# A change to a kernel

A Trainium2 kernel in Tile. Each change is traced through the code before it is run; then its result is given, and at the end why.

## The inputs

From the reference program:

~~~python
D_MODEL = 1024
BATCH = 1
SEQ = 512
DEPTH = 1
GRID_W = 64
CTX_LEN = 256
H_RET = 4
RET_DK = 128
RET_DV = 128
RET_W = H_RET * RET_DV
H_GDN = 4
GDN_DK = 128
GDN_DV = 128
GDN_W = H_GDN * GDN_DV
SHORT_CONV = 3
CHUNK = 128
ROPE_BASE = 10000.0
N_STATE = 2 * RET_W + 2 * GDN_W + 4 * H_GDN
N_QUERY = 2 * RET_W + 2 * GDN_W + 2 * D_MODEL
N_IN = N_STATE + N_QUERY
N_EXPERTS = 64
TOP_K = 8
N_GROUPS = 8
TOPK_GROUPS = 4
D_EXPERT = 256
D_SHARED = 256
ROUTED_SCALE = 2.5
EXPERT_BLOCK = 128
EPS = 1e-6
D_MIX = D_MODEL
CONV_CH = D_MIX // 2
CONV_WIDTH = 31
N_HEADS = 8
HEAD_DIM = (D_MIX - CONV_CH) // N_HEADS
ATTN_W = N_HEADS * HEAD_DIM
NA_ROWS = 8
NA_COLS = 16
QB_W = 16
KB_W = 32
N_EXPERTS_2 = 16
D_EXPERT_2 = 2048
EC_FACTOR = 2
N_MOD = 6
NEG_INF = -1e30
W_IN_COLS = 2 * CONV_CH + 3 * ATTN_W
_drawn_inputs = setup_inputs
def setup_inputs(seed=0):
    out = dict(first_inputs(seed))
    for name, value in second_inputs(seed + 1).items():
        if name != "x":
            out[name + "_2"] = value
    return out
def setup_inputs(seed=0):
    import zlib
    import numpy as np
    out = dict(_drawn_inputs(seed))
    spreads = {}
    factors = {'norm_mix_post': 3.65,
     'norm_ffn_post': 5.486,
     'ret_gn_w': 4.362,
     'gdn_norm_w': 4.1,
     'ctx_2': 3.268,
     'b_mod_2': 4.5,
     'norm_mix_g_2': 8.0,
     'conv_b_2': 8.0,
     'conv_ln_g_2': 8.0,
     'conv_ln_b_2': 8.0,
     'rpb_2': 8.0,
     'norm_ffn_g_2': 8.0}
    for name, (base, spread) in spreads.items():
        noise = np.random.default_rng([zlib.crc32(name.encode()), seed]).standard_normal(out[name].shape)
        drawn = base * np.exp(spread * noise) if base else spread * noise
        out[name] = jnp.asarray(drawn.astype(out[name].dtype))
    for name, factor in factors.items():
        out[name] = (out[name] * factor).astype(out[name].dtype)
    return out
~~~

## The kernel

This version passes the check below. Parts that the changes do not touch are left out, as marked.

~~~python
import itertools
from contextlib import ExitStack
from types import SimpleNamespace
import numpy as np
import concourse.bass as bass
import concourse.tile as tile
from concourse import mybir
from concourse._compat import with_exitstack
F32 = mybir.dt.float32
F32R = mybir.dt.float32r
BF = mybir.dt.bfloat16
I32 = mybir.dt.int32
U32 = mybir.dt.uint32
AF = mybir.ActivationFunctionType
OP = mybir.AluOpType
AX = mybir.AxisListType
PSUM = bass.MemoryType.PSUM
DRAM = bass.MemoryType.DRAM
P = 128
D = 1024
ND = 8
NX = 512
NC_ = 256
NT = 768
EPS = 1e-6
DK = 128
RSQ_DK = DK ** -0.5
NE, FE, CAP, XB = 64, 256, 128, 96
FIRST = 4
FALLING = ((1, 192), (3, 128), (4, 104), (4, 96), (4, 88), (4, 80), (4, 76), (8, 72), (8, 64), (8, 56), (8, 48), (4, 40))
RANKED = [CAP] * FIRST + [c for n, c in FALLING for _ in range(n)]
HALF = (NE - FIRST - 1) // 2
RANK = list(range(FIRST + 1)) + [x for i in range(HALF) for x in (FIRST + 1 + i, NE - 1 - i)] + [FIRST + 1 + HALF]
ROOM = [RANKED[r] for r in RANK]
NARROW = 64
BLOCKS = [(r, lo, min(c - lo, CAP)) for r, c in enumerate(ROOM) for lo in range(0, c, CAP)]
NB, NS = len(BLOCKS), NX // CAP
C_ID, C_UI, C_LI, C_US, C_LS, C_ONE, C_IOTA = range(7)
N_SQ = 7
O_POS = N_SQ * 128
O_NM = O_POS + 8
O_LS8 = O_NM
O_TOK = O_LS8 + 64
O_ROOM = O_TOK + 4
O_RANK = O_ROOM + 64
O_END = O_RANK + 64
O_COS, O_SIN, O_DF, O_DB = 0, 4 * 64, 4 * 64 + 4 * 128, 4 * 64 + 5 * 128
def make_consts():
    p = np.arange(128)[:, None]
    f = np.arange(128)[None, :]
    sq = np.zeros((N_SQ, 128, 128), np.float32)
    sq[C_ID] = p == f
    sq[C_UI] = p <= f
    sq[C_LI] = p >= f
    sq[C_US] = p < f
    sq[C_LS] = p > f
    sq[C_ONE] = 1.0
    sq[C_IOTA] = f + 0 * p
    tok = np.arange(NX)
    inv = (10000.0 ** (-np.arange(32, dtype=np.float32) / np.float32(32))).astype(np.float32)
    ang = np.concatenate([(tok // 64).astype(np.float32)[:, None] * inv,
                          (tok % 64).astype(np.float32)[:, None] * inv], axis=-1)
    cos = np.cos(ang).astype(np.float32).reshape(4, 128, 64).transpose(1, 0, 2).reshape(128, 256)
    sin = np.sin(ang).astype(np.float32)
    sin = np.concatenate([-sin, sin], axis=-1).reshape(4, 128, 128).transpose(1, 0, 2).reshape(128, 512)
    i = np.arange(128, dtype=np.float32)
    pos = np.zeros((128, 8), np.float32)
    pos[:, 0] = 127 - i
    pos[:, 1] = i
    pos[:, 2] = i + 1
    pos[:, 3] = 128 - i
    pos[:, 4] = 128.0
    pos[:, 5] = i
    pos[:, 6] = [NE - e + (FIRST - e) * 2 ** 17 if e < FIRST else NE - e for e in range(128)]
    room = np.broadcast_to(np.array(ROOM + RANK, np.float32), (128, 2 * NE))
    ls8 = np.broadcast_to(np.tril(np.ones((8, 8), np.float32), -1).reshape(1, 64), (128, 64))
    tok = i[:, None] + 128.0 * np.arange(4, dtype=np.float32)[None]
    kept = np.concatenate([sq.transpose(1, 0, 2).reshape(128, N_SQ * 128), pos, ls8, tok, room], axis=1)
    first = np.concatenate([cos, sin, np.maximum(f - p, 0), np.maximum(p - f, 0)], axis=1)
    return kept.astype(np.float32), first.astype(np.float32)
R_C, R_CC, R_GMIX, R_GFFN, R_CONV, R_RGN, R_GGN = 0, 8, 16, 24, 32, 68, 72
R_C2, R_CC2, R_GMIX2, R_GFFN2, R_CB2, R_LNG, R_LNB = 76, 84, 92, 100, 108, 112, 116
NE2, FE2, CAP2 = 16, 2048, 64
BIG = float(1 << 20)
NW = 4
AHEAD, EARLY = 2, (2, 2, 3, 3)
W1, W2, W4, W5 = 5.5, 1.8, 6.0, 3.0
TAPS = 16
LOADS2, ORDER2 = 12, "vvvvbb"
BEFORE2, KEPT = 18, ("xt", "ct", "hxh", "hxl", "hch", "hcl", "ymh1", "yml1", "wmh1", "wml1", "mph", "mpl", "xr", "mix", "xg", "ey", "mob",
                     "hph", "hpl", "yc", "ya", "h4", "norm_final_g_2", "hid", "fin")
CW1, CW2 = 8.0, 8.0
IW = 4.0
CLASSES = (("z", 64, 12), ("s", 128, 24), ("u1", 256, 8), ("u2", 512, 12), ("u4", 1024, 12))
def slowly(steps, n):
    for _ in steps:
        for _ in range(n):
            yield
class K:
    def __init__(self, ctx, tc, a, out, dbg, stop):
        self.ctx, self.tc, self.a, self.out, self.dbg, self.stop = ctx, tc, a, out, dbg or {}, stop
        self.nc = tc.nc
        self.cp = ctx.enter_context(tc.tile_pool(name="cp", bufs=1))
        self.up = ctx.enter_context(tc.tile_pool(name="up", bufs=1))
        self.wpool, self.vpool = [ctx.enter_context(ExitStack()) for _ in range(2)]
        self.wp = self.wpool.enter_context(tc.tile_pool(name="wp", bufs=NW, side="right"))
        self.vp = self.vpool.enter_context(tc.tile_pool(name="vp", bufs=BEFORE2))
        self.before2 = True
        self.pp = ctx.enter_context(tc.tile_pool(name="pp", bufs=8, space=PSUM))
        self.dp = ctx.enter_context(tc.tile_pool(name="dp", bufs=1, space=DRAM))
        self.uid = 0
        self.chains, self.clock = [], 0.0
        self.w_lo = self.nc.gpsimd
    def nm(self, s):
        self.uid += 1
        return f"{s}_{self.uid}"
    @staticmethod
    def shaped(v, shape):
        if len(shape) == 2:
            return v.rearrange("p (a b) -> p a b", a=shape[0])
        if len(shape) == 3:
            return v.rearrange("p (a b c) -> p a b c", a=shape[0], b=shape[1])
        if len(shape) == 4:
            return v.rearrange("p (a b c d) -> p a b c d", a=shape[0], b=shape[1], c=shape[2])
        return v
    def ps(self, *shape):
        t = self.pp.tile([P, 512], F32, tag="b", name=self.nm("ps"))
        if not shape:
            return t
        return self.shaped(t[:, :int(np.prod(shape))], shape)
    def u(self, *shape, dt=F32, parts=P, name="u"):
        n = int(np.prod(shape))
        words = (n + 1) // 2 if dt == BF else n
        for tag, size, bufs in CLASSES:
            if words <= size:
                break
        else:
            raise ValueError(shape)
        words = size * (2 if dt == BF else 1)
        if tag == "u4" and name not in KEPT:
            assert self.before2
            t = self.vp.tile([P, words], dt, tag="v", name=self.nm(name))
        else:
            t = self.up.tile([P, words], dt, tag=tag, bufs=bufs, name=self.nm(name))
        return self.shaped(t[:parts, :n], shape)
    def wload(self, src):
        t = self.wp.tile([P, 2048], F32, tag="w", name=self.nm("w"))
        n = int(np.prod(src.shape[1:]))
        v = self.shaped(t[:, :n], tuple(src.shape[1:]))
        self.nc.sync.dma_start(v, src)
        return v
    def wrows(self, name, r0, n):
        return self.wload(self.a[name][r0:r0 + n * P].rearrange("(k p) f -> p k f", p=P))
    def wcols(self, name, c0, n):
        return self.wload(self.a[name][:, c0:c0 + n].rearrange("(k p) f -> p k f", p=P))
    def dump(self, name, ap, *idx):
        if name in self.dbg:
            d = self.dbg[name]
            self.nc.sync.dma_start(d[idx] if idx else d, ap)
    def rsqrt(self, x, n, name="rs"):
        nc = self.nc
        y, si, t = self.u(n, name=name), self.u(n, dt=I32, name="rqi"), self.u(n, name="rqu")
        nc.vector.tensor_scalar(si, x.bitcast(I32), 1, None, op0=OP.logical_shift_right)
        nc.vector.tensor_scalar(y.bitcast(I32), si, -1.0, float(0x5F3759DF), op0=OP.mult, op1=OP.add)
        nc.vector.tensor_mul(t, y, y)
        nc.vector.scalar_tensor_tensor(t, t, -0.5, x, op0=OP.mult, op1=OP.mult)
        nc.vector.scalar_tensor_tensor(y, t, 1.5, y, op0=OP.add, op1=OP.mult)
        nc.vector.tensor_mul(t, y, y)
        nc.vector.tensor_mul(t, t, x)
        c = self.u(n, name="rqc")
        nc.vector.tensor_scalar(c, t, 0.375, -1.25, op0=OP.mult, op1=OP.add)
        nc.vector.tensor_mul(c, c, t)
        nc.vector.scalar_tensor_tensor(y, c, 1.875, y, op0=OP.add, op1=OP.mult)
        return y
    def split(self, x, shape, lo=None, name="sp", tail=""):
        hi, low = [self.u(*shape, dt=F32R, name=name + c + tail) for c in "hl"]
        self.nc.scalar.copy(hi, x)
        (lo or self.nc.vector).tensor_sub(low, x, hi.bitcast(F32))
        return hi, low
# ... lines 180 to 304 left out
    def normed_T(self, tiles, A, B, name, perm=False):
# ... lines 306 to 315 left out
    def split_T(self, tiles, per, A, B, name, eng):
        nc, out = self.nc, []
        n = 1024 // per
        for i, big in enumerate(tiles):
            hi, lo = self.u(per, n, dt=F32R, name=name + "h"), self.u(per, n, dt=F32R, name=name + "l")
            for j in range(per):
                k = per * i + j
                nc.scalar.activation(hi[:, j], big[:, j], AF.Identity, scale=A[:, k:k + 1], bias=B[:, k:k + 1])
                eng.tensor_scalar(big[:, j], big[:, j], A[:, k:k + 1], B[:, k:k + 1], op0=OP.mult, op1=OP.add)
            eng.tensor_sub(lo, big, hi.bitcast(F32))
            out += [(hi[:, j], lo[:, j]) for j in range(per)]
# ... lines 327 to 343 left out
    def phase_a(self):
# ... lines 345 to 347 left out
        xt = [self.u(D, name="xt") for _ in range(4)]
        ct = [self.u(D, name="ct") for _ in range(2)]
        for t in range(2):
            nc.scalar.dma_start(ct[t], a["ctx"][t * P:(t + 1) * P])
        for t in range(4):
            nc.scalar.dma_start(xt[t], a["x"][t * P:(t + 1) * P])
# ... lines 354 to 356 left out
        self.start(self.rows_T(ct, hc, "hc", 5), self.rows_T(xt, hx, "hx", 4))
# ... lines 358 to 399 left out
    def w_stream(self, name, tiles, ahead, depth=1):
# ... lines 401 to 404 left out
        tiles = [(2048, "a")]
# ... lines 406 to 468 left out
        be, la, g, gl, eg, egl, et, neg = [new(n) for n in ("be", "la", "g", "gl", "eg", "egl", "et", "neg")]
# ... lines 470 to 472 left out
        nc.vector.tensor_scalar(be, be, 1.0, None, op0=OP.add)
# ... lines 474 to 520 left out
    def conv_silu(self, parts, ct):
        nc = self.nc
        taps = [self.col[:, R_CONV + 12 * i + ct:][:, :1] for i in range(3)]
# ... lines 524 to 692 left out
    def gdn_scan(self, g):
# ... lines 694 to 705 left out
        for step in range(6):
# ... lines 707 to 711 left out
            if step:
# ... lines 713 to 716 left out
                for i, (d, h) in enumerate(ch):
                    vp = self.u(P, name="vp")
                    nc.vector.scalar_tensor_tensor(vp, p1[:, i], col(self.neg, d, h), V[d, h], op0=OP.mult, op1=OP.add)
                    V[d, h] = vp
# ... lines 721 to 794 left out
    def gdn_inverse(self, g):
# ... lines 796 to 824 left out
        def part(Ls, nI, d, b0, out):
# ... lines 826 to 840 left out
            for i in range(nI):
                for m in range(2):
                    lo, hi = q(2 * m), q(2 * m + 1)
                    nc.tensor.matmul(p1[hi, i], L[lo, i, hi], Tc[lo, b0 + i], start=True, stop=True,
# ... lines 845 to 852 left out
            for i in range(nI):
                s = b0 + i
                for m in range(2):
                    lo, hi = q(2 * m), q(2 * m + 1)
                    if d == 1 or m == 0:
                        nc.tensor.matmul(p2[hi, i], Uc[hi, s], Pc[hi, i], start=True, stop=True,
                                         tile_position=(64 * m + 32, 64 * m + 32))
                    if d == 0 or m == 1:
                        nc.tensor.matmul(p2[lo, i], Pc[hi, i], Uc[hi, s], start=True, stop=True,
# ... lines 862 to 897 left out
        live = []
# ... lines 899 to 1031 left out
    def mix_out(self):
        nc = self.nc
        mT, parts = [self.u(2, NX, name="mT") for _ in range(4)], []
        raw = [[self.wrows(n, 256 * i, 2) for i in range(2)] for n in ("w_gdn_out", "w_ret_out")]
        for br in (1, 0):
# ... lines 1037 to 1041 left out
            for i, y in enumerate(self.yT[br]):
                hi, lo = self.split(y, (2, NX), name="ym", tail=str(br))
                ys += [(hi[:, j], lo[:, j]) for j in range(2)]
                ws += [self.split(raw[1 - br][i][:, j], (D,), nc.gpsimd, "wm", str(br)) for j in range(2)]
            for dt_ in range(8):
# ... lines 1047 to 1052 left out
                else:
# ... lines 1054 to 1058 left out
                    if dt_ % 2:
                        hi, lo = self.split(mT[dt_ // 2], (2, NX), name="mp")
                        parts += [(hi[:, j], lo[:, j]) for j in range(2)]
# ... lines 1062 to 1075 left out
    def square_split(self, raw, hf, wait):
        if hf == 0:
            self.wsq = [[], []]
        for w in raw:
            for _ in range(wait):
                yield
            hi, lo = self.split(w[:, :, hf * 512:hf * 512 + 512], (2, 512), self.nc.gpsimd, "wq")
            self.wsq[hf] += [(hi[:, j], lo[:, j]) for j in range(2)]
    def square_mm(self, x, raw, step):
        for hf in range(2):
            while len(self.wsq[hf]) < ND:
                self.tick()
            if hf == 0:
                self.start(self.square_split(raw, 1, 2))
# ... lines 1090 to 1100 left out
    def phase_b(self):
# ... lines 1102 to 1104 left out
        self.x1 = [self.u(D, name="xr") for _ in range(4)]
# ... lines 1106 to 1129 left out
        for p in range(n + 1):
# ... lines 1131 to 1142 left out
            while nl < (EARLY[p] if p < NS else min(NB, b + 1 + AHEAD)):
                r, lo, _ = BLOCKS[nl]
                if lo == 0:
# ... lines 1146 to 1157 left out
                    self.tick()
                self.ex_T(st[p + 1])
            if p > 0:
                self.ex_down(st.pop(p - 1))
            self.tick()
            if b == 8:
                self.start(slowly(self.over_plan(), 4))
            if p == n - 15:
                self.start(self.ctx2_rows())
            if p == n - 5:
                gb = self.load_bcast("norm_ffn_post")
                G = self.bcast_row(mcol[:, 40:48, 0], "G2")
                nc.gpsimd.tensor_mul(G, G, gb)
        wkv = [self.wcols("w_in_2", 1536 + 256 * i, 256) for i in range(2)]
        self.w_stream("w_in_2", [(c + 256 * i + P * j, "a") for i in range(2) for j in range(2) for c in (512, 0)] +
                      [(c + 256 * i, m) for i in range(2) for c, m in ((1024, "c"), (1536, "c"), (2048, "r"))], 3, 2)
        self.w_lo = nc.vector
        for i in range(2):
            self.w_fetch(i)
        self.overflow()
        ys, zs = [[self.u(D, name=n) for _ in range(4)] for n in ("moe", "mob")]
        for t in range(4):
            nc.sync.dma_start(ys[t], self.acc[0][t * P:(t + 1) * P])
            nc.sync.dma_start(zs[t], self.acc[1][t * P:(t + 1) * P])
        for i in range(2):
            for _ in self.w_split(i, 0):
                pass
        wkv += [self.wcols("w_in_2", 1536 + 256 * i, 256) for i in (2, 3)]
        for t in range(4):
            nc.vector.tensor_add(ys[t], ys[t], zs[t])
            self.dump("moe1", ys[t], slice(t * P, t * P + P))
        del zs
        self.x2 = self.x1
        self.hp = []
        self.start(self.to_mixer(ys, G))
        self.kv_done = False
        self.w_fetch(2)
        self.ctx2_kv(wkv)
        self.kv_done = True
        self.drain()
    def to_mixer(self, ys, G):
        nc, mcol = self.nc, self.mcol2
        st = []
        for p in range(2):
            ss = self.u(2, name="ss")
            for i in range(2):
                nc.scalar.activation(self.u(D, dt=BF, name="junk"), ys[2 * p + i], AF.Square, accum_out=ss[:, i:i + 1])
            st.append(ss)
        for p in range(2):
            nc.vector.tensor_scalar(st[p], st[p], 1.0 / D, EPS, op0=OP.mult, op1=OP.add)
            rs, ss = self.rsqrt(st[p], 2), self.u(2, name="ss")
            for i in range(2):
                y, x = ys[2 * p + i], self.x2[2 * p + i]
                nc.vector.scalar_tensor_tensor(y, y, rs[:, i:i + 1], G, op0=OP.mult, op1=OP.mult)
                nc.vector.tensor_add(x, x, y)
                self.dump("x2", x, slice((2 * p + i) * P, (2 * p + i) * P + P))
                nc.scalar.activation(self.u(D, dt=BF, name="junk"), x, AF.Square, accum_out=ss[:, i:i + 1])
            st[p] = ss
            yield
        for p in range(2):
            nc.vector.tensor_scalar(st[p], st[p], 1.0 / D, EPS, op0=OP.mult, op1=OP.add)
            rs = self.rsqrt(st[p], 2)
            for i in range(2):
                t = 2 * p + i
                if i:
                    nc.scalar.activation(ys[t], self.x2[t], AF.Copy, scale=rs[:, i:i + 1])
                else:
                    nc.vector.tensor_scalar(ys[t], self.x2[t], rs[:, i:i + 1], None, op0=OP.mult)
            yield
        while not self.kv_done:
            yield
        B, self.hp = mcol[:, 0:8, 0], []
        for k in range(ND):
            if k % 2 == 0:
                hi, lo = [self.u(2, NX, dt=F32R, name="hp" + c) for c in "hl"]
            pt, raw = self.ps(4, P), self.u(NX, name="hpr")
            self.transposes(pt, [x[:, k * P:(k + 1) * P] for x in ys])
            turned = lambda v: v.rearrange("p (m r c) -> p r m c", m=8, c=8)
            src = pt.rearrange("p t f -> p (t f)").rearrange("p (r m c) -> p r m c", m=8, c=8)
            nc.scalar.activation(turned(hi[:, k % 2]), src, AF.Identity, scale=self.A2x[:, k:k + 1], bias=B[:, k:k + 1])
            nc.vector.tensor_scalar(turned(raw), src, self.A2x[:, k:k + 1], B[:, k:k + 1], op0=OP.mult, op1=OP.add)
            nc.gpsimd.tensor_sub(lo[:, k % 2], raw, hi[:, k % 2].bitcast(F32))
            self.hp.append((hi[:, k % 2], lo[:, k % 2]))
    def to_experts(self, t, mixed):
        nc, x = self.nc, self.x1[t]
        ss = mixed[0]
        yield
        v = self.u(1, name="fv")
        nc.vector.tensor_add(v, ss[:, 0:1], ss[:, 1:2])
        nc.vector.tensor_scalar(v, v, 1.0 / D, EPS, op0=OP.mult, op1=OP.add)
        rs = self.rsqrt(v, 1)
        for hf in range(2):
            h = slice(hf * 512, hf * 512 + 512)
            nc.vector.scalar_tensor_tensor(x[:, h], mixed[1 + hf], rs, x[:, h], op0=OP.mult, op1=OP.add)
        xT = self.u(ND, P, name="x1T")
        yield from self.wait(W1)
        nc.scalar.activation(self.u(D, dt=BF, name="junk"), x, AF.Square, accum_out=self.sq1[t // 2][:, t % 2:t % 2 + 1])
        for i in range(2):
            pt = self.ps(4, P)
            self.transposes(pt, [x[:, k * P:(k + 1) * P] for k in range(4 * i, 4 * i + 4)])
            if i == 0:
                nc.scalar.copy(xT[:, 0:4], pt)
            else:
                nc.vector.tensor_copy(xT[:, 4:8], pt)
        self.xT1[t] = xT
    def rows_T(self, tiles, bigs, name, wait):
        nc, n = self.nc, len(tiles)
        per = 1024 // (n * P)
        ss = self.u(n, name="ss")
        for t, x in enumerate(tiles):
            nc.scalar.activation(self.u(D, dt=BF, name="junk"), x, AF.Square, accum_out=ss[:, t:t + 1])
            yield
        nc.vector.tensor_scalar(ss, ss, 1.0 / D, EPS, op0=OP.mult, op1=OP.add)
        rs = self.rsqrt(ss, n)
        for t, x in enumerate(tiles):
            nc.vector.tensor_scalar(x, x, rs[:, t:t + 1], None, op0=OP.mult)
        for _ in range(wait):
            yield
        for k in range(ND):
            if k % per == 0:
                bigs.append(self.u(per, n * P, name=name))
            pt = self.ps(n, P)
            self.transposes(pt, [x[:, k * P:(k + 1) * P] for x in tiles])
            nc.scalar.copy(bigs[-1][:, k % per], pt.rearrange("p t f -> p (t f)"))
            yield
    def route_setup(self):
        nc, cp, a = self.nc, self.cp, self.a
        self.wr = self.u(ND, NE, name="wr")
        nc.scalar.dma_start(self.wr, a["w_router"].rearrange("(k p) e -> p k e", p=P))
        shift = self.ps()[:, :NE]
        self.acc_mm(shift, [(self.mcol[:, 24 + k:25 + k, 0].to_broadcast([P, P]), self.wr[:, k]) for k in range(ND)])
        self.lsh = self.u(NE, name="lsh1")
        nc.scalar.copy(self.lsh, shift)
        nc.vector.tensor_mul(self.wr, self.wr, self.Af[:, :, None].to_broadcast([P, ND, NE]))
        self.rbias = self.u(NE, name="rbias")
        nc.scalar.dma_start(self.rbias, a["router_bias"].to_broadcast([P, NE]))
        mk = self.mk = self.u(2, P, dt=BF, name="mk")
        nc.vector.tensor_copy(mk[:, 0], self.sq(C_US))
        nc.vector.memset(mk[:, 1], 1.0)
        self.selb = self.u(4, NE, dt=BF, name="selb")
        self.pm, self.wts = self.u(4, NE, name="pm"), self.u(4, NE, name="wtsk")
        self.sconst = self.u(4, 3, dt=BF, name="sconst")
        nc.vector.tensor_copy(self.sconst[:, :, 0], self.pos[:, 5:6].to_broadcast([P, 4]))
        for t in range(4):
            nc.vector.memset(self.sconst[:, t, 1:2], float(P * t))
        nc.vector.memset(self.sconst[:, :, 2], 1.0)
        self.aux = self.u(4, NE, 3, dt=BF, name="aux")
        self.iota4 = self.sq(C_IOTA)[:, None, :].to_broadcast([P, 4, P])
        self.cnt = cp.tile([NE, 1], F32, name="cnt")
        rr = self.u(2, NE, parts=NE, name="room")
        nc.scalar.dma_start(rr, a["consts"][:NE, O_ROOM:].rearrange("p (r e) -> p r e", r=2))
        self.room, self.rank = rr[:, 0], rr[:, 1]
        self.routed, self.turn = 0, 0
        self.sorted, self.table = False, {}
    def route(self, t, Ar, Br):
        nc = self.nc
        while t + 1 not in self.xT1:
            yield
        sq = self.sq1[t // 2]
        nc.vector.tensor_scalar(sq, sq, 1.0 / D, EPS, op0=OP.mult, op1=OP.add)
        rs = self.rsqrt(sq, 2)
        yield from self.wait(W2)
        ps = self.ps(2, NE)
# ... lines 1321 to 1328 left out
        for i in range(2):
            mix = self.u(D, name="mix")
            if t < 2:
                nc.vector.scalar_tensor_tensor(mix, self.x1[t + i], rs[:, i:i + 1], Ar, op0=OP.mult, op1=OP.mult)
            else:
                nc.scalar.activation(mix, self.x1[t + i], AF.Copy, scale=rs[:, i:i + 1])
                nc.gpsimd.tensor_mul(mix, mix, Ar)
            nc.gpsimd.tensor_add(mix, mix, Br)
            nc.scalar.dma_start(self.h2d[(t + i) * P:(t + i + 1) * P], mix)
            self.dump("h2", mix, slice((t + i) * P, (t + i + 1) * P))
            self.mixes[t + i] = mix
# ... lines 1340 to 1370 left out
        pp = self.ps(2, NE)
# ... lines 1372 to 1379 left out
        nc.vector.scalar_tensor_tensor(pm, pp, 1.0, sel, op0=OP.add, op1=OP.mult)
# ... lines 1381 to 1431 left out
    def first(self, st):
        while self.routed < 4:
            yield
        self.xg = [self.u(D, name="xg") for _ in range(4)]
        for t in range(4):
            self.nc.gpsimd.memset(self.xg[t], 0.0)
            self.nc.scalar.dma_start(self.acc[1][t * P:(t + 1) * P], self.xg[t])
# ... lines 1439 to 1452 left out
    def ex_gather(self, b, table=None):
        c = CAP if table else BLOCKS[b][2]
        idx, sw = table or self.table[b]
        self.nc.gpsimd.indirect_dma_start(out=self.xg[b % 4][:c], out_offset=None, in_=self.h2d,
                                          in_offset=bass.IndirectOffsetOnAxis(ap=idx[:c], axis=0),
                                          bounds_check=NX - 1, oob_is_err=False)
        return {"xg": self.xg[b % 4], "idx": idx, "sw": sw, "c": c}
    def ex_T(self, s):
        nc, c = self.nc, s["c"]
        m = s["m"] = NARROW if c <= NARROW else c
        if "row" in s:
            while s["row"] not in self.mixes:
                self.tick()
            s["xg"] = self.mixes.pop(s["row"])
        xT = s["xT"] = self.u(ND, m, name="xT")
        per = 512 // P if m > NARROW else ND
        for h in range(ND // per):
            pt = self.ps(per, m)
            self.transposes(pt, [s["xg"][:m, (per * h + k) * P:(per * h + k + 1) * P] for k in range(per)], m)
# ... lines 1472 to 1504 left out
    def ex_down(self, s):
        nc, c, m = self.nc, s["c"], s["m"]
        y = self.u(D, name="ey")[:c]
# ... lines 1508 to 1626 left out
        nc.vector.tensor_copy(ei, ef)
        self.xkd = self.dp.tile([P, XB, 8], F32, name="xkd")
        self.xed = self.dp.tile([XB, 1], I32, name="eidd")
        nc.scalar.dma_start(self.xkd, xk)
        nc.scalar.dma_start(self.xed.rearrange("x o -> o x"), ei)
    def over_slots(self, k8):
        nc = self.nc
        aux, r = self.u(4, 1, 3, dt=BF, name="oaux"), self.u(4, 1, name="ores")
        self.w_parts(aux, k8[:, 4:8].rearrange("p (t o) -> p t o", o=1), r)
        G = self.u(4, P, dt=BF, name="G")
        nc.vector.tensor_tensor(G, self.iota4, k8[:, 0:4, None].to_broadcast([P, 4, P]), op=OP.is_equal)
        ps = self.ps(1, 6)
        self.slot_mm(ps[:, 0], G, aux[:, :, 0])
        return self.slot_cols(ps, 1)
    def overflow(self):
        nc, tc = self.nc, self.tc
        n = nc.values_load(self.nX, min_val=0, max_val=XB)
        with tc.For_i(0, n, 1) as x:
            k8 = self.u(8, name="k8")
            nc.sync.dma_start(k8, self.xkd[:, bass.ds(x, 1)].rearrange("p o t -> p (o t)"))
            cell = self.u(1, dt=I32, parts=1, name="cell")
            nc.sync.dma_start(cell, self.xed[bass.ds(x, 1)])
            wg, wu, wd = self.expert_loads(nc.sync.value_load(cell, min_val=0, max_val=NE - 1))
            idx, sw = self.over_slots(k8)
            s = self.ex_gather(0, (idx, sw))
            s["wd"] = wd
            self.ex_T(s)
            self.ex_gu(s, wg, 0)
            self.ex_gu(s, wu, 1)
            self.ex_hT(s)
            self.ex_down(s)
    def ctx2_rows(self):
        nc, a, cp = self.nc, self.a, self.cp
        ct = [self.u(D, name="ct2") for _ in range(2)]
        for t in range(2):
            nc.scalar.dma_start(ct[t], a["ctx_2"][t * P:(t + 1) * P])
        gm, mcol = self.col[:, R_GMIX2:R_GMIX2 + 8], self.mcol2
        self.A2x = self.mod_cols(gm, mcol, 1, 0, "x2")
        Ac = self.mod_cols(gm, mcol, 1, 1, "c2")
        crow = self.u(P, name="crow")
        nc.scalar.dma_start(crow, a["conv_rows"])
        yield from self.wait(CW1)
        rs = self.rms_stats(ct)
        for t in range(2):
            nc.gpsimd.tensor_scalar(ct[t], ct[t], rs[:, t:t + 1], None, op0=OP.mult)
        yield from self.wait(CW2)
        self.hc2 = self.feat_T(ct, Ac, mcol[:, 0:8, 1], "hc2")
        yield
        self.cw = cp.tile([P, P], F32, name="cw")
        pt = self.ps(1, P)
        self.transposes(pt, [crow])
        nc.scalar.copy(self.cw, pt[:, 0])
    def ctx2_kv(self, w):
        nc, hc = self.nc, self.hc2
        self.kc = self.u(4, NC_, name="kc")
        self.vc = self.u(2, 512, name="vc")
        for i in range(2):
            for j in range(2):
                ps = self.feat(w[i], j, hc, NC_)
                nc.scalar.copy(self.kc[:, 2 * i + j], ps)
        for i in range(2):
            for t in range(2):
                ps = self.ps()[:, :256]
                self.dense(ps, [(hc[k][:, t * P:(t + 1) * P], w[2 + i][:, k]) for k in range(ND)], 4)
                nc.scalar.copy(self.vc[:, t, 256 * i:256 * i + 256], ps)
    def phase_c(self):
        nc, a = self.nc, self.a
        mcol = self.mcol2
        h = self.hp
        ys, taps = self.conv_mixer(h)
        qkv, rest = self.attn_proj(h, itertools.islice(taps, TAPS))
        self.attention(qkv, rest, itertools.chain(taps, self.conv_tail(ys)))
    def conv_mixer(self, h):
        nc = self.nc
        hn = [[v.rearrange("p (m r c) -> p r m c", m=8, c=8) for v in x] for x in h]
        ys, taps = [], []
        for i in range(2):
            vs = []
            for j in range(2):
                pg, pa = self.feat3(self.w_next()[0], hn, NX), self.feat3(self.w_next()[0], hn, NX)
                th, v = self.u(NX, name="cth"), self.u(NX + 30, name="cv")
                nc.gpsimd.memset(v[:, 0:15], 0.0)
                nc.gpsimd.memset(v[:, 15 + NX:], 0.0)
                nc.scalar.activation(th, pg, AF.Tanh, scale=0.5)
                nc.vector.scalar_tensor_tensor(v[:, 15:15 + NX], th, 1.0, pa, op0=OP.add, op1=OP.mult)
                vs.append(v)
            ys.append(self.u(2, NX, name="cy"))
            taps.append(self.conv_taps(i, vs, ys[i]))
            if i == 0:
                for _ in taps[0]:
                    pass
        return ys, taps[1]
    def conv_taps(self, i, vs, y):
        nc = self.nc
        for k in range(31):
            for j in range(2):
                tap = self.cw[:, 4 * k + 2 * i + j:][:, :1]
                if k == 0:
                    nc.vector.tensor_scalar(y[:, j], vs[j][:, 0:NX], tap, None, op0=OP.mult)
                else:
                    nc.vector.scalar_tensor_tensor(y[:, j], vs[j][:, k:k + NX], tap, y[:, j], op0=OP.mult, op1=OP.add)
            yield
    def conv_tail(self, ys):
        nc = self.nc
        yt = [self.u(2, 512, name="yct") for _ in range(2)]
        for ct in range(4):
            y = ys[ct // 2][:, ct % 2]
            nc.scalar.activation(y, y, AF.Identity, scale=0.5, bias=self.col[:, R_CB2 + ct:R_CB2 + ct + 1])
            yield
            pt = self.ps(4, P)
            self.transposes(pt, [y[:, t * P:(t + 1) * P] for t in range(4)])
            yield
            for t in range(2):
                nc.vector.tensor_copy(yt[t][:, :, ct * P:(ct + 1) * P], pt[:, 2 * t:2 * t + 2])
            yield
        st, mv, ve = self.u(4, 6, name="cst"), self.u(4, 2, name="cmv"), self.u(4, name="cve")
        for t in range(4):
            x = yt[t // 2][:, t % 2]
            nc.vector.bn_stats(st[:, t], x)
            nc.vector.bn_aggr(mv[:, t], st[:, t])
            yield
        nc.vector.tensor_scalar(ve, mv[:, :, 1], EPS, None, op0=OP.add)
        rs = self.rsqrt(ve, 4)
        gb = self.u(2, 4, name="clg")
        nc.vector.tensor_scalar(gb.rearrange("p a b -> p (a b)"), self.col[:, R_LNG:R_LNG + 8], 0.5, None, op0=OP.mult)
        yield
        for t in range(4):
            x = yt[t // 2][:, t % 2]
            nc.vector.tensor_scalar(x, x, mv[:, t, 0:1], rs[:, t:t + 1], op0=OP.subtract, op1=OP.mult)
            yield
        self.yc = []
        for ct in range(4):
            pt = self.ps(4, P)
            self.transposes(pt, [yt[t // 2][:, t % 2, ct * P:(ct + 1) * P] for t in range(4)])
            yield
            if ct % 2 == 0:
                yc = self.u(2, NX, name="yc")
            z, th = yc[:, ct % 2], self.u(NX, name="czt")
            nc.vector.tensor_scalar(z, pt.rearrange("p a b -> p (a b)"), gb[:, 0, ct:ct + 1], gb[:, 1, ct:ct + 1],
                                    op0=OP.mult, op1=OP.add)
            nc.scalar.activation(th, z, AF.Tanh)
            yield
            nc.vector.scalar_tensor_tensor(z, th, 1.0, z, op0=OP.add, op1=OP.mult)
            yield
            self.yc.append(z)
    def attn_proj(self, h, taps):
        nc = self.nc
        qT = [self.u(2, NX, name="aq") for _ in range(2)]
        kT = [self.u(2, NX, name="ak") for _ in range(2)]
        V = [self.u(2, 512, name="av") for _ in range(2)]
        Vb = [self.u(512, name="avb") for _ in range(3)]
        Vt = [V[t // 2][:, t % 2] for t in range(4)]
        def half(i):
            for dst, scl in ((qT, 0.125), (kT, 1.0)):
                for j in range(2):
                    ps, w = self.ps(), self.w_next()[0]
                    yield from self.paced(ps, self.three([(w[0][:, k], w[1][:, k]) for k in range(ND)], h), 3)
                    nc.scalar.activation(dst[i][:, j], ps, AF.Copy, scale=scl)
            w = self.w_next()
            for t in range(4):
                ps, o = self.ps()[:, :256], slice(t * P, t * P + P)
                yield from self.paced(ps, self.three([[v[:, o] for v in h[k]] for k in range(ND)],
                                                     [[v[:, k % 4] for v in w[k // 4]] for k in range(ND)]), 6)
                nc.scalar.copy(Vt[t][:, 256 * i:256 * i + 256], ps)
# ... lines 1791 to 1849 left out
                    nc.tensor.matmul(pos[pr][64 * h:64 * h + 64, n * P:(n + 1) * P],
                                     vloc[n][c][:, f] if c < 2 else self.vc[:, c - 2, f], st[u]["pT"][h][:, c],
                                     start=(c == 0), stop=(c == 3), tile_position=(0, 64 * h))
            del st[u]
            if n == 3:
                self.start(norm(pr))
        def norm(pr):
            sm, rb = sums.pop(pr), self.u(512, name="arb")
            nc.vector.reciprocal(sm, sm)
            yield
            pt = self.ps(4, P)
            for n in range(4):
                for h in range(2):
                    nc.tensor.matmul(pt[64 * h:64 * h + 64, n], sm[:, n, h:h + 1].to_broadcast([P, 64]), self.ident,
                                     start=True, stop=True, tile_position=(0, 64 * h))
            nc.scalar.copy(rb, pt.rearrange("p a b -> p (a b)"))
            if pr % 2 == 0:
                ya[:] = [self.u(2, NX, name="ya")]
            v, four = ya[0][:, pr % 2], lambda x: x.rearrange("p (m r c) -> p m r c", m=8, c=8)
            nc.vector.tensor_mul(v.rearrange("p (r m c) -> p m r c", m=8, c=8), four(pos.pop(pr)), four(rb))
            self.ya.append(v)
        bias(0)
        nu = len(units)
        self.ya, ya = [], []
        for t in range(nu + 3):
            if t < nu:
                scores(t)
            if 0 <= t - 1 < nu:
                probs(t - 1)
            for _ in range(4):
                next(dense, None)
            if 0 <= t - 2 < nu:
                turn(t - 2)
            for _ in range(4):
                next(dense, None)
            if 0 <= t - 3 < nu:
                values(t - 3)
            if t == 6:
                for _ in dense:
                    pass
                self.wo2 = [self.wrows("w_out_2", 256 * i, 2) for i in range(4)]
            self.tick()
            for _ in range(4 if t > 4 else 2):
                next(fill, None)
        for _ in fill:
            pass
        self.drain()
    def phase_d(self):
        nc, cp, a, mcol = self.nc, self.cp, self.a, self.mcol2
        wo = self.wo2
        wr = self.u(ND, NE2, name="wr2")
        nc.scalar.dma_start(wr, self.a["w_router_2"].rearrange("(k p) e -> p k e", p=P))
        y = self.yc + self.ya
        for i in range(4):
            self.dump("yconv", y[i], slice(i * P, i * P + P))
            self.dump("yattn", y[4 + i], slice(i * P, i * P + P))
        A = self.A2f = self.mod_cols(self.col[:, R_GFFN2:R_GFFN2 + 8], mcol, 4, 0, "f2")
        G = self.bcast_halves(mcol[:, 16:24, 0], "G21")
        gh = self.split_row(mcol[:, 40:48, 0], "G22")
        aff = self.u(NX, parts=NE2, name="aff")
        self.wt2 = self.u(4, NE2, name="wt2")
        mk = self.mk2 = self.u(2, P, dt=BF, name="mk2")
        nc.vector.tensor_copy(mk[:, 0], self.sq(C_US))
        nc.vector.memset(mk[:, 1], 1.0)
        shift = self.ps()[:, :NE2]
        self.acc_mm(shift, [(mcol[:, 24 + k:25 + k, 0].to_broadcast([P, P]), wr[:, k]) for k in range(ND)])
        lsh = self.u(NE2, name="lsh")
        nc.scalar.copy(lsh, shift)
        nc.vector.tensor_mul(wr, wr, A[:, :, None].to_broadcast([P, ND, NE2]))
        hs, sums = [None] * 4, [self.u(2, name="ss") for _ in range(4)]
        xT = [None] * 4
        def step(t, hf, ps):
            hh, m = slice(hf * 512, hf * 512 + 512), self.u(512, name="mx")
            x = self.x2[t][:, hh]
            nc.vector.tensor_mul(m, ps, G[hf])
            nc.vector.tensor_add(x, x, m)
            nc.scalar.activation(self.u(512, dt=BF, name="junk2"), x, AF.Square, accum_out=sums[t][:, hf:hf + 1])
            if hf == 0:
                xT[t] = []
            self.start(self.afford(t, hf, sums[t], hs, wr, lsh, xT[t], aff))
        self.vpool.close()
        self.before2, self.loads2 = False, {}
        self.vp = self.vpool.enter_context(self.tc.tile_pool(name="vq", bufs=4, reuse_waits="tile"))
        for i in range(4):
            self.load2(i)
        self.plain_mm(y, wo, step)
        self.wpool.close()
        self.wp = self.wpool.enter_context(self.tc.tile_pool(name="wq", bufs=2, side="right", reuse_waits="tile"))
        for i in (4, 5):
            self.load2(i)
        self.drain()
        self.rank2(aff)
        self.fin = self.load_bcast("norm_final_g_2")
        xT = self.expert2_in(0, hs)
        for e in range(NE2):
            nxt = (lambda: self.expert2_in(e + 1, hs)) if e + 1 < NE2 else (lambda: None)
            xT = self.expert2(e, xT, gh, nxt)
    def split_row(self, cols, name):
        nc = self.nc
        dst, ps = self.u(512, name=name), self.ps(4, P)
        for j in range(2):
            for k in range(4):
                dg = self.u(P, name="dg")
                nc.vector.tensor_scalar(dg, self.ident, cols[:, 4 * j + k:4 * j + k + 1], None, op0=OP.mult)
                nc.tensor.matmul(ps[64 * j:64 * j + 64, k], self.ones[:, 0:64], dg, start=True, stop=True,
                                 tile_position=(0, 64 * j))
        nc.scalar.copy(dst, ps.rearrange("p a b -> p (a b)"))
        return dst
    def afford(self, t, hf, ss, hs, w, lsh, xT, aff):
        nc, x = self.nc, self.x2[t]
        yield
        pt = self.ps(4, P)
        self.transposes(pt, [x[:, k * P:(k + 1) * P] for k in range(4 * hf, 4 * hf + 4)])
        xT.append(self.u(4, P, name="x2T"))
        nc.scalar.copy(xT[hf], pt)
        if hf == 0:
            return
        v = self.u(1, name="fv")
        nc.vector.tensor_add(v, ss[:, 0:1], ss[:, 1:2])
        nc.vector.tensor_scalar(v, v, 1.0 / D, EPS, op0=OP.mult, op1=OP.add)
        rs = self.rsqrt(v, 1)
        yield
        ps = self.ps()
        self.acc_mm(ps[:, :NE2], [(xT[k // 4][:, k % 4], w[:, k]) for k in range(ND)])
        yield
        lg, mx, sm, af = self.u(NE2, name="lg2"), self.u(1, name="mx2"), self.u(1, name="sm2"), self.wt2[:, t]
        nc.vector.scalar_tensor_tensor(lg, ps[:, :NE2], rs, lsh, op0=OP.mult, op1=OP.add)
        nc.vector.tensor_reduce(mx, lg, axis=AX.X, op=OP.max, negate=True)
        nc.scalar.activation(af, lg, AF.Exp, bias=mx, accum_out=sm)
        nc.vector.reciprocal(sm, sm)
        nc.vector.tensor_scalar(af, af, sm, None, op0=OP.mult)
        yield
        nc.tensor.transpose(ps[:NE2, P:2 * P], af, self.ident)
        nc.vector.tensor_copy(aff[:, t * P:(t + 1) * P], ps[:NE2, P:2 * P])
        h = hs[t] = self.u(D, name="h4")
        nc.scalar.activation(h, x, AF.Copy, scale=rs)
    def rank2(self, cur):
        nc, cp = self.nc, self.cp
        v = self.u(CAP2, parts=NE2, name="tval")
        for r in range(8):
            s = slice(8 * r, 8 * r + 8)
            nc.vector.max(v[:, s], cur)
            nc.vector.match_replace(cur, v[:, s], cur, -1e30)
        pt = self.ps(4, NE2)
        self.transposes(pt, [cur[:, t * P:(t + 1) * P] for t in range(4)], NE2)
        sel, selb = self.u(4, NE2, name="sel2"), self.u(4, NE2, dt=BF, name="selb2")
        nc.vector.tensor_scalar(selb, pt, -1e29, None, op0=OP.is_lt)
        nc.vector.tensor_scalar(sel, pt, -1e29, None, op0=OP.is_lt)
        pp = self.ps(4, NE2)
        for t in range(4):
            self.acc_mm(pp[:, t], [(self.mk2[:, 1], selb[:, i]) for i in range(t)] + [(self.mk2[:, 0], selb[:, t])])
        self.sl2 = self.u(4, NE2, name="sl2")
        nc.vector.scalar_tensor_tensor(self.sl2, pp, 1.0, sel, op0=OP.add, op1=OP.mult)
        nc.vector.tensor_scalar(self.sl2, self.sl2, -1.0, None, op0=OP.add)
    def expert2_in(self, e, hs):
        nc = self.nc
        Gt = self.u(4, CAP2, name="Gt2")
        for t in range(4):
            self.tc.keep_in_program_order(nc.vector.tensor_scalar(
                Gt[:, t], self.sq(C_IOTA)[:, :CAP2], self.sl2[:, t, e:e + 1], None, op0=OP.is_equal))
        px = self.ps()
        for t in range(4):
            for j in range(2):
                nc.tensor.matmul(px[64 * j:64 * j + 64], Gt[:, t], hs[t][:, 512 * j:512 * j + 512],
                                 start=(t == 0), stop=(t == 3), tile_position=(0, 64 * j))
        xg, xT = self.u(4, P, name="xg2"), self.u(2, 4, CAP2, name="xT2")
        nc.vector.tensor_copy(xg.rearrange("p a b -> p (a b)"), px)
        pt = self.ps(4, P)
        self.transposes(pt, [xg[:, c] for c in range(4)])
        sh = [P, 2, 4, CAP2]
        cols = lambda v: v.rearrange("p (j c o) -> p j c o", j=2, o=1).to_broadcast(sh)
# ... lines 2021 to 2035 left out
    def load2(self, n):
        if n >= LOADS2 * NE2:
            return
        e, i = divmod(n, LOADS2)
        src = self.a["w_expert_2"][e, :, 4096 * i:4096 * i + 4096].rearrange("p (q f) -> p q f", q=8)
        t = (self.vp if ORDER2[n % len(ORDER2)] == "v" else self.wp).tile([P, 4096], F32, tag="w", name=self.nm("w"))
        t = self.shaped(t, (8, 512))
        for q in range(0, 8, 2) if n == LOADS2 * NE2 - 1 else (slice(0, 8),):
# ... lines 2044 to 2046 left out
    def next2(self):
        n = min(self.loads2)
        self.load2(n + len(ORDER2))
# ... lines 2050 to 2070 left out
        py = self.ps()
# ... lines 2072 to 2129 left out
def layout(inputs):
# ... lines 2131 to 2154 left out
    for i, (n, dl) in enumerate(((0, 2), (1, 1), (3, 0))):
        col, key = 16 * n + 8 * gp + c0, min(max(16 * n - 8, 0), 32) + 8 * m + c
        lo = np.clip(col - 8, 0, 48)
        dr, dc = r - r0 + 7 + 0 * (m + c), np.clip(15 + 8 * (m + dl - 2 - gp) + c - c0 + 0 * r, 0, 30)
        valid = (key >= lo) & (key < lo + 16) & (r >= 0)
# ... lines 2160 to 2174 left out
~~~

## The check

Each version is built for the chip and then run in the instruction-level simulator with its race detector on. The run must end, and the outputs must be finite and agree with the reference within bounds. A version can fail by a data race, a semaphore race, a deadlock, NaN or inf, wrong values, a read of memory that it has not written, or a refusal by the build. The simulator fills memory that was never written with NaN and refuses most reads of bytes that still belong to an earlier tile. Tile gives a tile its slot at its first write; tiles of one tag take their slots in the order in which the code first writes them, while other ready work may be reordered; a deadlock over slots is found when the kernel is built. The race detector takes semaphore waits and drains, with what follows from them, as order. Queue order serves between TensorE's matmuls and transposes, except in the row-tile case below; on another engine it does not order a compute instruction's write after an earlier compute instruction's read, whatever the distance. It also counts as data races, when nothing orders them, two engines on one PSUM bank and 32-partition quadrant, reads included; two matmuls from different row tiles of one tiling mode into one bank and quadrant; and two Pool instructions in which different Q7 cores both read or both write the same 16 partitions, the cores being counted from each operand's start partition. A wait on an engine's compute instruction covers its earlier compute instructions. Most reads of SBUF or PSUM bytes last written under another tensor's name are refused, padding included.

## Change 1, to the kernel above

~~~diff
--- before.py
+++ after.py
@@ -86,12 +86,12 @@
 AHEAD, EARLY = 2, (2, 2, 3, 3)
 W1, W2, W4, W5 = 5.5, 1.8, 6.0, 3.0
 TAPS = 16
-LOADS2, ORDER2 = 12, "vvvvbb"
-BEFORE2, KEPT = 18, ("xt", "ct", "hxh", "hxl", "hch", "hcl", "ymh1", "yml1", "wmh1", "wml1", "mph", "mpl", "xr", "mix", "xg", "ey", "mob",
+LOADS2, ORDER2 = 12, "vvvvvbb"
+BEFORE2, KEPT = 20, ("xt", "ct", "hxh", "hxl", "ymh1", "yml1", "wmh1", "wml1", "mph", "mpl", "xr", "mix", "xg", "ey", "mob",
                      "hph", "hpl", "yc", "ya", "h4", "norm_final_g_2", "hid", "fin")
 CW1, CW2 = 8.0, 8.0
 IW = 4.0
-CLASSES = (("z", 64, 12), ("s", 128, 24), ("u1", 256, 8), ("u2", 512, 12), ("u4", 1024, 12))
+CLASSES = (("z", 64, 12), ("s", 128, 24), ("u1", 256, 8), ("u2", 512, 12), ("u4", 1024, 10))
 def slowly(steps, n):
     for _ in steps:
         for _ in range(n):
@@ -1929,13 +1929,13 @@
             self.start(self.afford(t, hf, sums[t], hs, wr, lsh, xT[t], aff))
         self.vpool.close()
         self.before2, self.loads2 = False, {}
-        self.vp = self.vpool.enter_context(self.tc.tile_pool(name="vq", bufs=4, reuse_waits="tile"))
-        for i in range(4):
+        self.vp = self.vpool.enter_context(self.tc.tile_pool(name="vq", bufs=5, reuse_waits="tile"))
+        for i in range(5):
             self.load2(i)
         self.plain_mm(y, wo, step)
         self.wpool.close()
         self.wp = self.wpool.enter_context(self.tc.tile_pool(name="wq", bufs=2, side="right", reuse_waits="tile"))
-        for i in (4, 5):
+        for i in (5, 6):
             self.load2(i)
         self.drain()
         self.rank2(aff)
~~~

### Trace

1. Inventory. Hunk 1: `ORDER2` goes from 6 to 7 letters (5 v, 2 b). `BEFORE2` goes from 18 to 20. `hch` and `hcl` leave `KEPT`, so they go to pool `vp`, tag `v`. Class `u4` drops from 12 slots to 10. Hunk 2: `vq` goes from 4 to 5 slots, `load2` is called for 0..4 instead of 0..3, and after `wq` opens, for 5, 6 instead of 4, 5.

2. Space. A `v` or `u4` slot is 1024 words, 4 KiB. Before: 18·4 + 12·4 = 120 KiB. After: 20·4 + 10·4 = 120 KiB. `vq` holds 5 tiles of 4096 words, 80 KiB, which equals the 20·4 = 80 KiB of the closed `vp`. `wq` stays at 2·16 KiB. The total does not grow.

3. Is the load order still consistent? `load2(n)` picks the pool by `n % 7`. First trips: n = 0..4 are v, 5 and 6 are b. `next2` calls `load2(n + len(ORDER2))`: n = 0 loads 7 (7%7 = 0, v), and n = 5 loads 12 (12%7 = 5, b). A middle trip: n = 96 is 5 mod 7, and 103 is also 5. Last: n = 184 loads 191, and n = 185 asks for 192, which returns by `n >= LOADS2 * NE2`. Each new tile has the pool of the tile being consumed, so the prefetch depth matches 5 + 2. The consumption rule inside `next2` is partly left out.

4. `hch`/`hcl` in `vp`: for the context, n·P = 256 and `per` = 4, so there are two tiles of 1024 words for each half, 4 in all. They are made while `before2` is true, so the assert holds. Pool `v` gains 4 users and 2 slots; its full population depends on lines left out.

5. Does `u4` with 10 slots hold the x parts in phase A? `hx` gives 4 tiles, each with h and l: 8. `xt` (4) and `ct` (2) are read by `rows_T` before the split and can be released. 8 ≤ 10, so these alone fit.

6. `mix_out`, br = 1: `self.split(y, (2, NX), name="ym", tail=str(br))` makes `ymh1` and `yml1` for each y. `raw` has two row tiles for each branch, so i = 0, 1, giving 4 tiles. `self.split(raw[1 - br][i][:, j], (D,), ..., "wm", str(br))` over j = 0, 1 gives 4 splits, 8 tiles. All are 1024 words and all are in `KEPT`, so 12 `u4` tiles are made before `for dt_ in range(8)`. The i = 0 trip takes 6. The i = 1 trip takes 2 for `ym` and 2 for the first `wm`, reaching 10, and the last h and l need slots 11 and 12. Their release must come from matmuls in the `dt_` loop. Its reads are left out, but `ys` and `ws` are collected for that loop; this already suggests a slot cycle.

7. A second place, with printed lines: `to_mixer`. `self.x1` holds four `xr` tiles, and `self.x2 = self.x1`. `phase_d` later reads and writes `self.x2[t]` in `step`, and `afford` reads it. So the 4 `u4` slots stay taken throughout. For k = 0, 2, 4, 6, `hi, lo` of shape (2, NX) named `hph`/`hpl` take 2 slots each: 4+2 = 6, 8, 10 at k = 4. At k = 6 the demand is 12 against 10.

8. Can any of the first ten be released before k = 6 writes? After the `tensor_sub` in `to_mixer`, which reads `hi`, `hph`/`hpl` are read only through `self.hp`, by `conv_mixer(self.hp)` and `attn_proj`. `feat3` is given the whole `hn`, and `half` runs `three(...)` over `range(ND)` with all of `h`. The v projections in `half` still read the first pairs, and the q/k groups that come before them need pairs 6 and 7 to finish. The first pair can be freed only after reads belonging to these groups. `xr` waits for phase D, which waits for `self.yc` and `self.ya`. Thus the k = 6 write waits for readers that need the k = 6 data: a cycle. Reordering gives little way out, since the accumulating groups use eight `pp` banks, and many more than eight groups read each pair.

9. Later demand: `xr` 4 + `yc` 2 + `ya` 2 = 8, and the four `h4` tiles reach 12. There the last h4 tiles could wait for `plain_mm` to finish with `y`; a delay, as far as the printed lines show.

10. Weighing. The ring arithmetic of the weight loads and the space close. The `u4` count does not: 12 simultaneously live tiles against 10 slots in `to_mixer`, and very likely earlier in `mix_out`. Both hold on every schedule with tags served in code order. The forecast is a deadlock over slots, found at the build.

Verdict before the run: it deadlocks (chance of passing: 3 in 100).

### Result

The version deadlocked.

~~~text
DeadlockException: Deadlock detected!
Tile wmh1_1217_5917 (needed by I-5919, InstTensorCopy from kernel.py::177) is waiting for a slot of tag 'u4' of pool 'up' (bufs=10); all of that tag's slots are held by wmh1_1209_5901, wmh1_1211_5905, wmh1_1215_5913, wml1_1210_5902, wml1_1212_5906, wml1_1216_5914, ymh1_1207_5897, ymh1_1213_5909, yml1_1208_5898, yml1_1214_5910.
Tile w_1298_6303 (needed by I-6304, InstDMACopy from kernel.py::150) is waiting for a slot of tag 'w' of pool 'wp' (bufs=4); all of that tag's slots are held by w_1204_5891, w_1205_5893, w_1206_5895, w_1297_6301.
Tile ps_1249_6060 (needed by I-6061, InstMatmult from kernel.py::208) is waiting for a slot of tag 'b' of pool 'pp' (bufs=8); all of that tag's slots are held by ps_1220_5923, ps_1225_5952, ps_1227_5970, ps_1228_5976, ps_1230_5982, ps_1231_5991, ps_1239_6023, ps_1240_6028.
Tile gt_1309_6351 (needed by I-6352, InstDMACopy from kernel.py::1048) is waiting for a slot of tag 'u2' of pool 'up' (bufs=12); all of that tag's slots are held by gt_1219_5921, gt_1224_5950, gt_1229_5980, gt_1238_6021, gt_1248_6058, gt_1253_6087, gt_1258_6117, gt_1264_6155, gt_1295_6284, gt_1301_6309, gt_1305_6330, sT_1243_6043.
If the tiles on a line above must be live at the same time, raise bufs= for their tag or give some of them another tag.
  line 2171, in kernel: with tile.TileContext(nc, schedule_with_timeline_sim=True) as tc:
~~~

## Trying a fix

Steps 6 and 7 found it: `wmh1_1217` needs an eleventh `u4` slot, and the ten holders are four `ymh1`/`yml1` and six `wmh1`/`wml1`. A repair must shed two live tiles into the enlarged `vp`, here and wherever twelve meet: `mph`/`mpl`, `mix`/`xg` and `hph`/`hpl`, each with `xr`.

~~~diff
--- before.py
+++ after.py
@@ -1041,5 +1041,5 @@
             ws, ys = [], []
             for i, y in enumerate(self.yT[br]):
-                hi, lo = self.split(y, (2, NX), name="ym", tail=str(br))
+                hi, lo = self.split(y, (2, NX), name="ym", tail=str(br * (1 - i)))
                 ys += [(hi[:, j], lo[:, j]) for j in range(2)]
                 ws += [self.split(raw[1 - br][i][:, j], (D,), nc.gpsimd, "wm", str(br)) for j in range(2)]
@@ -1058,5 +1058,5 @@
                         self.start(self.square_split(self.wo, 0, 3))
                     if dt_ % 2:
-                        hi, lo = self.split(mT[dt_ // 2], (2, NX), name="mp")
+                        hi, lo = self.split(mT[dt_ // 2], (2, NX), name="mp", tail="b" if dt_ == 7 else "")
                         parts += [(hi[:, j], lo[:, j]) for j in range(2)]
         return parts
@@ -1230,5 +1230,5 @@
         for k in range(ND):
             if k % 2 == 0:
-                hi, lo = [self.u(2, NX, dt=F32R, name="hp" + c) for c in "hl"]
+                hi, lo = [self.u(2, NX, dt=F32R, name="hp" + c + ("b" if k == ND - 2 else "")) for c in "hl"]
             pt, raw = self.ps(4, P), self.u(NX, name="hpr")
             self.transposes(pt, [x[:, k * P:(k + 1) * P] for x in ys])
@@ -1328,5 +1328,5 @@
         nc.scalar.activation(sc, lg, AF.Exp, scale=-1.0)
         for i in range(2):
-            mix = self.u(D, name="mix")
+            mix = self.u(D, name="mix" if t < 2 else "mixb")
             if t < 2:
                 nc.vector.scalar_tensor_tensor(mix, self.x1[t + i], rs[:, i:i + 1], Ar, op0=OP.mult, op1=OP.mult)
@@ -1940,7 +1940,8 @@
         self.drain()
         self.rank2(aff)
-        self.fin = self.load_bcast("norm_final_g_2")
         xT = self.expert2_in(0, hs)
         for e in range(NE2):
+            if e == NE2 - 1:
+                self.fin = self.load_bcast("norm_final_g_2")
             nxt = (lambda: self.expert2_in(e + 1, hs)) if e + 1 < NE2 else (lambda: None)
             xT = self.expert2(e, xT, gh, nxt)
~~~

Each early peak falls from twelve `u4` tiles to ten, and `vp` gets two more beside its two added slots; space is unchanged. In phase D, `xr` and `h4` hold eight, so the final norm row is loaded only before the last expert, leaving two slots for `hid`. The risks are the left-out uses of `hid` and `self.fin`, and `vp` with the four `hch`/`hcl` tiles, though the message names no waiter on `v`. Chance of passing: 66 in 100.

The patched version passed the check.

The run ends without deadlock, while 10 `u4` slots, 20 `vp` slots and the five-slot `vq` stay, so the patch cures the fault and keeps the change. It does not show each edit to be needed. "must shed two live tiles" was proved only for `mix_out`; for `mph`/`mpl`, `mix`/`xg` and the `self.fin` move, left-out uses were guessed. Step 6 alone found the stall of `wmh1_1217`; step 7 counts `to_mixer`.

## Why change 1 failed

A tile takes its slot at its first write, and a tag serves its tiles in code order; the check says so. Where all tiles of a group are written before any of them can be released, the tag needs a slot for each. Before the change the 12 slots of `("u4", 1024, 12)` fitted the twelve tiles of `mix_out` exactly. Moving `hch` and `hcl` to tag `v` did nothing for that peak.

On a chip. The build stops while the instructions are being ordered, so no program exists and nothing reaches a chip.

The trace in hindsight. The forecast was right. Step 6 decided it: six tiles after the first trip, ten within the second, slots 11 and 12 missing, and the message names exactly those ten holders. Step 6 rested on left-out lines of the `dt_` loop for the releases; the message bears it out, since no holder was released.

Steps 7 and 8 named a second cycle in `to_mixer`, four `xr` plus eight `hph`/`hpl` against 10. The message does not list it, and it was never run with all twelve in `u4` at 10 slots: the patched version sends the last `hp` pair to `v`, which leaves ten.

Step 9's wait of the last `h4` tiles was run at 10 slots and brought no deadlock. The doubts of steps 3 and 4, over `next2` and the fuller `v` pool, are settled for the simulator: the patched version keeps the seven-letter `ORDER2` and `hch`/`hcl` in `v`, adds two tiles to `v` at each of the four places it edits for that, and passes.

To carry over. When a change moves slots from one tag to another, count for every phase the tiles of the shrunken tag that are still held from earlier, such as `xr`, together with those that are first written before any of them can be released, not only in the phase whose names were moved.
